# A change to a kernel

A Trainium2 kernel in raw Bass. Each change is traced through the code before it is run; then its result is given, and at the end why.

## The inputs

From the reference program:

~~~python
D_MODEL = 1024
BATCH = 1
SEQ = 512
DEPTH = 2
CHUNK = 64
D_MIX = D_MODEL
CONV_CH = D_MIX // 4
CONV_WIDTH = 31
HEAD_DIM = 64
N_Q_HEADS = (D_MIX // 2) // HEAD_DIM
N_KV_HEADS = 2
Q_PER_KV = N_Q_HEADS // N_KV_HEADS
ATTN_WIDTH = N_Q_HEADS * HEAD_DIM
KV_WIDTH = N_KV_HEADS * HEAD_DIM
WINDOW = 128
WINDOW_CHUNKS = WINDOW // CHUNK
ROPE_THETA = 500000.0
ROPE_DIM = HEAD_DIM // 4
GMLP_WIDTH = D_MIX // 4
GMLP_HEADS = 4
GMLP_HEAD_DIM = GMLP_WIDTH // GMLP_HEADS
GMLP_BLOCK = 128
OFF_CONV = 0
OFF_Q = OFF_CONV + 2 * CONV_CH
OFF_K = OFF_Q + ATTN_WIDTH
OFF_V = OFF_K + KV_WIDTH
OFF_GMLP = OFF_V + KV_WIDTH
D_IN = OFF_GMLP + 2 * GMLP_WIDTH
N_EXPERTS = 16
N_GROUPS = 4
EXPERTS_PER_GROUP = N_EXPERTS // N_GROUPS
TOP_K = 2
D_EXPERT = D_MODEL // 2
LN_EPS = 1e-5
DN_ALPHA = (2 * DEPTH) ** 0.25
DN_BETA = (8 * DEPTH) ** -0.25
kernel_name = 'hybrid_conv_swa_gmlp_moe_block'
_drawn_inputs = setup_inputs
def setup_inputs(seed: int = 0) -> dict:
    key = jax.random.key(seed)
    ks = jax.random.split(key, 24)
    f32 = jnp.float32
    def nrm(k, shape, scale):
        return jax.random.normal(k, shape, f32) * scale
    return {
        'x': nrm(ks[0], (BATCH, SEQ, D_MODEL), 1.0),
        'w_in': nrm(ks[1], (DEPTH, D_MODEL, D_IN), D_MODEL ** -0.5),
        'b_in': nrm(ks[2], (DEPTH, D_IN), 0.02),
        'conv_w': nrm(ks[3], (DEPTH, CONV_WIDTH, CONV_CH), CONV_WIDTH ** -0.5),
        'conv_b': nrm(ks[4], (DEPTH, CONV_CH), 0.02),
        'conv_ln_g': 1.0 + nrm(ks[5], (DEPTH, CONV_CH), 0.02),
        'conv_ln_b': nrm(ks[6], (DEPTH, CONV_CH), 0.02),
        'attn_sinks': nrm(ks[7], (DEPTH, N_Q_HEADS), 0.5),
        'gmlp_ln_g': 1.0 + nrm(ks[8], (DEPTH, GMLP_WIDTH), 0.02),
        'gmlp_ln_b': nrm(ks[9], (DEPTH, GMLP_WIDTH), 0.02),
        'gmlp_w_s': nrm(ks[10], (DEPTH, GMLP_HEADS, GMLP_BLOCK, GMLP_BLOCK), GMLP_BLOCK ** -0.5),
        'gmlp_b_s': 1.0 + nrm(ks[11], (DEPTH, GMLP_HEADS, GMLP_BLOCK), 0.02),
        'w_out': nrm(ks[12], (DEPTH, D_MIX, D_MODEL), (D_MIX ** -0.5) * DN_BETA),
        'b_out': nrm(ks[13], (DEPTH, D_MODEL), 0.02),
        'ln_mix_g': 1.0 + nrm(ks[14], (DEPTH, D_MODEL), 0.02),
        'ln_mix_b': nrm(ks[15], (DEPTH, D_MODEL), 0.02),
        'w_router': nrm(ks[16], (D_MODEL, N_EXPERTS), D_MODEL ** -0.5),
        'router_bias': nrm(ks[17], (N_EXPERTS,), 0.01),
        'exp_w_gate': nrm(ks[18], (DEPTH, N_EXPERTS, D_MODEL, D_EXPERT), D_MODEL ** -0.5),
        'exp_w_up': nrm(ks[19], (DEPTH, N_EXPERTS, D_MODEL, D_EXPERT), D_MODEL ** -0.5),
        'exp_w_down': nrm(ks[20], (DEPTH, N_EXPERTS, D_EXPERT, D_MODEL), (D_EXPERT ** -0.5) * DN_BETA),
        'ln_ffn_g': 1.0 + nrm(ks[21], (DEPTH, D_MODEL), 0.02),
        'ln_ffn_b': nrm(ks[22], (DEPTH, D_MODEL), 0.02),
    }
def setup_inputs(seed=0):
    import zlib
    import numpy as np
    out = dict(_drawn_inputs(seed))
    spreads = {}
    factors = {'conv_b': 3.059,
     'conv_ln_g': 4.06,
     'conv_ln_b': 5.261,
     'attn_sinks': 29.626,
     'gmlp_ln_g': 5.831,
     'gmlp_ln_b': 7.469,
     'gmlp_b_s': 5.387}
    for name, (base, spread) in spreads.items():
        noise = np.random.default_rng([zlib.crc32(name.encode()), seed]).standard_normal(out[name].shape)
        drawn = base * np.exp(spread * noise) if base else spread * noise
        out[name] = __import__('jax').numpy.asarray(drawn.astype(out[name].dtype))
    for name, factor in factors.items():
        out[name] = (out[name] * factor).astype(out[name].dtype)
    return out
~~~

## The kernel

This version passes the check below. Parts that the changes do not touch are left out, as marked.

~~~python
from contextlib import ExitStack
import numpy as np
import concourse.bass as bass
from concourse import mybir
F32 = mybir.dt.float32
BF16 = mybir.dt.bfloat16
I32 = mybir.dt.int32
F32R = mybir.dt.float32r
ALU = mybir.AluOpType
ACT = mybir.ActivationFunctionType
AX = mybir.AxisListType
P = 128
D = 1024
KD = D // P
T = 512
TT = T // P
DEPTH = 2
# ... lines 18 to 27 left out
E = 16
# ... lines 29 to 33 left out
ALPHA = (2 * DEPTH) ** 0.25
PIECE = 256
NPIECE = D_IN // PIECE
MAXCH = 48
# ... lines 38 to 40 left out
K_ID, K_IOTA, K_KE, K_KG, K_DEST = 0, 128, 256, 272, 276
NCONST = 284
# ... lines 43 to 47 left out
PIECES = NPIECE + 4
PIECE_FREE = {3: 3, 4: 4, 5: 6, 6: 8, 7: 10, 8: 12, 9: 14}
HALVES = 6
SLOTS = 3
POOL_HALF = 5
def build(nc, a):
    ctx = ExitStack()
    with ctx:
        def sem(name):
            return ctx.enter_context(nc.semaphore(name))
# ... lines 58 to 60 left out
        wh = [sb(f"wh{i}", [P, 2048], F32R) for i in range(SLOTS)]
        wl = [sb(f"wl{i}", [P, 2048], F32R) for i in range(SLOTS)]
        xTh = sb("xTh", [P, KD * T], F32R)
        xTl = sb("xTl", [P, KD * T], F32R)
        xtok = sb("xtok", [P, TT, D])
# ... lines 66 to 69 left out
        xg, ysb, sg = moemem[:, 0:1024], moemem[:, 1024:2048], moemem[:, 2048:2560]
# ... lines 71 to 73 left out
        rows3 = slot[0][0][:, 0:3072].rearrange("p (r n) -> p r n", r=3)
# ... lines 75 to 78 left out
        ycomb = [slot[0][1 + i // 2][:, 2048 * (i % 2):2048 * (i % 2) + 2048].rearrange("p (r n) -> p r n", r=2)
# ... lines 80 to 84 left out
        wraw = [slot[1][0][:, 2048 * i:2048 * i + 2048] for i in range(2)]
# ... lines 86 to 96 left out
        cst = sb("cst", [P, NCONST])
        col = sb("col", [P, NCOL])
        wr = sb("wr", [P, KD, E])
        ident = cst[:, K_ID:K_ID + P]
# ... lines 101 to 104 left out
        small = sb("small", [P, 160])
        startf = sb("startf", [P, DEPTH, E + 1])
        starti = sb("starti", [P, DEPTH * (E + 1)], I32)
        toki = sb("toki", [P, MAXCH], I32)
        dsti = sb("dsti", [P, MAXCH], I32)
        gatef = sb("gatef", [P, MAXCH])
# ... lines 111 to 114 left out
        eps = small[:, 0:1]
        mhalf = small[:, 1:5]
        bn6 = small[:, 8:20]
        mv = small[:, 20:28]
# ... lines 119 to 124 stand in the diff
        lg, ex, sel, smk, key, oh1, oh2, kk = (
            scr[:, 64 * i:64 * i + 64].rearrange("p (j e) -> p j e", j=TT) for i in range(8))
        pr = scr[:, 512:608].rearrange("p (g m) -> p g m", m=6)
# ... lines 128 to 135 left out
        tabf = scr[:, 752:752 + MAXCH]
        tab2 = scr[:, 800:800 + MAXCH]
        hotA = scr[:, 1024:2048].rearrange("p (q s) -> p q s", q=8)
        lgT = scr[0:E, 1024:1536]
        hotB = scr[:, 2048:2048 + 8 * 2 * MAXCH].rearrange("p (q v c) -> p q v c", q=8, v=2)
        wrp = [x[:, 0:KD * E].rearrange("p (k e) -> p k e", k=KD) for x in (wh[0], wl[0])]
        bank = [ctx.enter_context(nc.psum_tensor(f"bank{i}", [P, 512], F32)) for i in range(8)]
        x1d = [nc.dram_tensor(f"x1_rows{l}", [T, D], F32, kind="Internal").ap() for l in range(DEPTH)]
        yd = [nc.dram_tensor(f"y_rows{l}", [2 * T, D], F32, kind="Internal").ap() for l in range(DEPTH)]
        const_in, ones_set = sem("const_in"), sem("ones_set")
        col_in, mixc_in, row_in, gm_in = sem("col_in"), sem("mixc_in"), sem("row_in"), sem("gm_in")
        xT_in = [sem(f"xT_in{i}") for i in range(4)]
        xtok_in, wr_in = sem("xtok_in"), sem("wr_in")
        wraw_in = [sem(f"wraw_in{i}") for i in range(2)]
        rows_in = sem("rows_in")
        wexp_in = [[sem(f"{n}_in{r}") for n in ("gate", "up", "down")] for r in range(2)]
        dve_chain, pool_chain = sem("dve_chain"), sem("pool_chain")
        xT_high, xT_low = sem("xT_high"), sem("xT_low")
        piece_high, piece_low, last_low = sem("piece_high"), sem("piece_low"), sem("last_low")
        proj_done = sem("proj_done")
        proj_act, proj_dve = sem("proj_act"), sem("proj_dve")
        sig_set, glu_read, rot_done, rot_used = sem("sig_set"), sem("glu_read"), sem("rot_done"), sem("rot_used")
        odd_taps, odd_copied, conv_acc, mean_done, cen_set, sq_set, var_done, cvar_set, crs_set, diag_set, spread_done = (
            sem(n) for n in ("odd_taps", "odd_copied", "conv_acc", "mean_done", "cen_set", "sq_set", "var_done",
                             "cvar_set", "crs_set", "diag_set", "spread_done"))
        conv_norm, conv_raw, conv_high, conv_low = (
            sem(n) for n in ("conv_norm", "conv_raw", "conv_high", "conv_low"))
        v_turned, v_set, voff_in = sem("v_turned"), sem("v_set"), sem("voff_in")
        gv_turned, gvar_set, grstd_set, gvh_set, gvn_set, gm_done, gm_raw, gm_high, gm_low = (
            sem(n) for n in ("gv_turned", "gvar_set", "grstd_set", "gvh_set", "gvn_set", "gm_done",
                             "gm_raw", "gm_high", "gm_low"))
        ws_zeroed = sem("ws_zeroed")
        mask_set, s_done, s_max, p_done, pn_done, pt_done, pt_act, pt_dve, o_done, o_high, o_low = (
            sem(n) for n in ("mask_set", "s_done", "s_max", "p_done", "pn_done", "pt_done", "pt_act", "pt_dve",
                             "o_done", "o_high", "o_low"))
        xb_done, op_quarter, op_half, op_done = sem("xb_done"), sem("op_quarter"), sem("op_half"), sem("op_done")
        ln_var, ln_rstd, ln_norm, ln_scaled, ln_out = (
            sem(n) for n in ("ln_var", "ln_rstd", "ln_norm", "ln_scaled", "ln_out"))
        x1_stored, tr_done, tr_high, tr_low = sem("x1_stored"), sem("tr_done"), sem("tr_high"), sem("tr_low")
        wr_high, wr_low = sem("wr_high"), sem("wr_low")
        lgT_done, lgT_set = sem("lgT_done"), sem("lgT_set")
        lg_done, rt_sub, rt_exp, rt_sel, rk_done, rt_hot, tab_done, tab_set = (
            sem(n) for n in ("lg_done", "rt_sub", "rt_exp", "rt_sel", "rk_done", "rt_hot", "tab_done", "tab_set"))
        idx_set, gathered, dst_set = sem("idx_set"), sem("gathered"), sem("dst_set")
        gather_sent, scatter_sent = sem("gather_sent"), sem("scatter_sent")
        cur_set, scattered = sem("cur_set"), sem("scattered")
        xg_turned, xgT_high, xgT_low = sem("xg_turned"), sem("xgT_high"), sem("xgT_low")
        half_high, half_low, half_low_pool, half_used = (
            sem(n) for n in ("half_high", "half_low", "half_low_pool", "half_used"))
        split_done = [sem(f"{n}_split") for n in ("gate", "up", "down")]
        he_first = sem("he_first")
# ... lines 187 to 193 stand in the diff
            return eng.value_load(starti[0:1, bass.ds(l * (E + 1) + e, 1)], min_val=0, max_val=MAXCH - 1)
        def chunk_loops(eng, l, body):
            with eng.Fori(0, E // 2) as pair:
                starts = [first_chunk(eng, l, 2 * pair + r) for r in range(2)]
                for r in range(2):
                    if r == 1:
                        starts.append(first_chunk(eng, l, 2 * pair + 2))
# ... lines 201 to 207 stand in the diff
            return c * HALVES + (2 * (piece + 1) + SLOTS - HALVES * back)
        def lows_done(c, i):
            return c * (HALVES - 1) + (i + 1 if i < POOL_HALF else i)
        @block.sync
        def _(sp):
# ... lines 213 to 222 left out
            def load_piece(l, q):
                n = PIECES * l + q
# ... lines 225 to 229 left out
                dst = wraw[n % 2].rearrange("p (k n) -> p k n", n=src.shape[2])
                sp.dma_start(dst, src).then_inc(wraw_in[n % 2], 16)
            def load_expert(l, e, r, piece):
                w = a[("exp_w_gate", "exp_w_up", "exp_w_down")[piece]]
                k = KF if piece == 2 else KD
# ... lines 235 to 248 stand in the diff
                    sp.dma_start(xraw[:, 0:2, :], a["x_t"][0:256, :].rearrange("(k p) t -> p k t", p=P))\
                      .then_inc(xT_in[0], 16)
# ... lines 251 to 255 left out
                    sp.dma_start(cst[:, :], a["const"]).then_inc(const_in, 16)
                    mix_params(l)
                else:
                    sp.dma_start(col[:, :], a["cols"][l]).then_inc(col_in, 16)
# ... lines 260 to 271 stand in the diff
                sp.wait_ge(s_done, TT * (l + 1))
                sp.wait_ge(gm_done, 2 * (l + 1))
                sp.dma_start(rows3, a["rows_mix"][l].partition_broadcast(P)).then_inc(rows_in, 16)
# ... lines 275 to 282 left out
                sp.wait_ge(last_low, l + 1)
                sp.wait_ge(piece_low, (PIECES - 1) * (l + 1))
                load_expert(l, 1, 1, 0)
                sp.wait_ge(ln_out, TT * (2 * l + 1))
                load_expert(l, 0, 0, 0)
                sp.wait_ge(tab_set, l + 1)
                sp.wait_ge(xg_turned, first_chunk(sp, l, 0) * 2 + 2 * (l + 1))
                load_expert(l, 1, 1, 2)
                with sp.Fori(1, E // 2) as pair:
                    for r in range(2):
                        e = 2 * pair + r
                        done = first_chunk(sp, l, e - 1)
                        for piece in range(3):
                            sp.wait_ge(split_done[piece], done)
                            load_expert(l, e, r, piece)
                sp.wait_ge(split_done[0], first_chunk(sp, l, E - 1))
                sp.dma_start(rows3[:, 0:2, :], a["rows_ffn"][l].partition_broadcast(P)).then_inc(rows_in, 16)
                if l + 1 == DEPTH:
                    load_choices(l)
            for j in range(TT):
                sp.wait_ge(ln_out, TT * (2 * DEPTH - 1) + j + 1)
                sp.dma_start(a["out"][P * j:P * j + P, :], xtok[:, j, :]).then_inc(out_stored, 16)
            sp.wait_ge(out_stored, 16 * TT)
        @block.tensor
        def _(pe):
            def product(out, xs, ws, first, last):
                for n, (i, k) in enumerate(((0, 0), (1, 0), (0, 1))):
                    mm = pe.matmul(out, xs[i], ws[k], start=(first and n == 0), stop=(last and n == 2))
                return mm
            def project(l):
                task = [0]
                def channels(q, m, part=None):
                    t = task[0]
                    c = slice(0, T) if part is None else slice(T // 2 * part, T // 2 * part + T // 2)
                    if t >= 4 and t - 2 in PROJ_ACT:
                        pe.wait_ge(proj_act, l * len(PROJ_ACT) + PROJ_ACT.index(t - 2) + 1)
                    elif t >= 4:
                        pe.wait_ge(proj_dve, l * len(PROJ_DVE) + PROJ_DVE.index(t - 2) + 1)
                    pe.wait_ge(piece_low, (PIECES - 1) * l + q + 1)
                    n = (PIECES * l + q) % SLOTS
                    w = [x[:, :].rearrange("p (k n) -> p k n", k=KD) for x in (wh[n], wl[n])]
                    for k in range(KD):
                        if l == 0 and t == 0 and k % 2 == 0:
                            pe.wait_ge(xT_low, k // 2 + 1)
                        mm = product(bank[t if t < 4 else t % 2][:, c], [w[i][:, k, P * m:P * m + P] for i in range(2)],
# ... lines 328 to 343 left out
                else:
# ... lines 345 to 347 left out
                    for part in range(2):
                        task[0] = 0
                        pe.wait_ge(tr_low, 2 * TT * q + 4 * (part + 1))
# ... lines 351 to 382 left out
            def turn_values(l):
                if l == 0:
                    pe.wait_ge(const_in, 16)
                pe.wait_ge(proj_act, l * len(PROJ_ACT) + PROJ_ACT.index(9) + 1)
# ... lines 387 to 390 left out
            def turn_gates(l):
                pe.wait_ge(proj_act, l * len(PROJ_ACT) + PROJ_ACT.index(11) + 1)
# ... lines 393 to 460 left out
            def spatial(l, m):
# ... lines 462 to 466 left out
                for j in range(TT):
                    for g in range(2):
                        h = 2 * m + g
                        mm = pe.matmul(bank[2][64 * g:64 * g + 64, P * j:P * j + P], gv[:, j, 64 * h:64 * h + 64],
                                       wsT[:, h, :], start=True, stop=True)
                mm.then_inc(gm_done, 1)
            def out_weights(l, q):
                s = (PIECES * l + q) % SLOTS
                return [x[:, :].rearrange("p (k n) -> p k n", k=4) for x in (wh[s], wl[s])]
            def out_rows(l, n, j, lo, hi):
                for k in range(lo, hi):
                    q = NPIECE + 2 * n + k // 4
                    if k % 4 == 0 and q < PIECES - 1:
                        pe.wait_ge(piece_low, (PIECES - 1) * l + q + 1)
                    elif k % 4 == 0:
                        pe.wait_ge(last_low, l + 1)
# ... lines 483 to 496 left out
            def out_second(l):
# ... lines 498 to 500 left out
                for j in range(TT):
                    out_rows(l, 1, j, 0, KD).then_inc(op_done, 1)
                    if j >= 2:
# ... lines 504 to 511 stand in the diff
                mm.then_inc(tr_done, 1)
            def logits(l):
                pe.wait_ge(tr_low, 2 * TT * (2 * l + 1))
# ... lines 515 to 520 left out
                for j in range(TT):
                    mm = pe.transpose(bank[1][:, E * j:E * j + E], lgT[:, P * j:P * j + P], ident[0:E, 0:E])
# ... lines 523 to 552 left out
            def widen(c, i):
                piece, _, s = halves(i)
# ... lines 555 to 566 left out
                mm.then_inc(half_used, 1)
            def narrow(l, c, i):
# ... lines 569 to 583 left out
                mm.then_inc(half_used, 1)
            def chunk(l, c):
# ... lines 586 to 594 left out
                turn_gathered(c + 1, l, 1)
                pe.wait_ge(he_set, c + 2)
                turn_hidden(1)
# ... lines 598 to 603 stand in the diff
                attend(l, 0)
                turn_probs(l, 1)
                scores(l, 3)
# ... lines 607 to 622 left out
                pe.wait_ge(tab_set, l + 1)
                pe.sem_inc(he_turned, 2)
                for i in range(2):
# ... lines 626 to 631 stand in the diff
                return col[:, C_BIN + i:C_BIN + i + 1]
            def tile(l, t):
                act.wait_ge(proj_done, PROJ * l + t + 1)
                return bank[t if t < 4 else t % 2][:, :]
            def piece(l, q):
                n = PIECES * l + q
                act.wait_ge(wraw_in[n % 2], 16 * (n // 2 + 1))
                if q in PIECE_FREE:
                    act.wait_ge(proj_done, PROJ * l + PIECE_FREE[q])
                elif q == PIECES - 1:
                    act.wait_ge(op_quarter, l + 1)
                act.activation(wh[n % SLOTS][:, :], wraw[n % 2], ACT.Copy).then_inc(piece_high, 1)
            def project(l):
                if l == 0:
                    piece(l, 0)
                    for i in range(4):
                        act.wait_ge(xT_in[i], 16)
                        act.activation(xparts[0][:, 2 * i:2 * i + 2, :], xraw[:, 2 * i:2 * i + 2, :], ACT.Copy)\
                           .then_inc(xT_high, 1)
                    piece(l, 1)
                act.wait_ge(col_in, 16 * (l + 1))
                for m in range(2):
                    if l == 0 and m == 1:
                        piece(l, 2)
# ... lines 656 to 659 left out
                piece(l, 3)
                for m in range(4):
                    if m == 0:
                        piece(l, 4)
# ... lines 664 to 693 left out
            def odd_copy(l, m):
                act.wait_ge(odd_taps, 2 * l + m + 1)
                act.activation(cv[:, m, :], bank[7 - 4 * m][:, :], ACT.Copy).then_inc(odd_copied, 1)
# ... lines 697 to 705 left out
            def conv_split(l):
                act.wait_ge(proj_done, PROJ * (l + 1))
                for m in range(2):
                    act.wait_ge(conv_raw, 2 * l + m + 1)
                    act.activation(xparts[0][:, m, :], cv[:, m, :], ACT.Copy).then_inc(conv_high, 1)
            def gm_split(l, m):
                act.wait_ge(gm_raw, 2 * l + m + 1)
                act.activation(xparts[0][:, 6 + m, :], gmr[:, m, :], ACT.Copy).then_inc(gm_high, 1)
# ... lines 714 to 731 left out
            def heads_high(l, b):
                n = TT * l + b
                act.wait_ge(o_done, n + 1)
                act.activation(xparts[0][:, 2:6, P * b:P * b + P].rearrange("p m (c q) -> p m c q", c=2),
                               bank[3][:, :].rearrange("p (c m q) -> p m c q", c=2, m=4), ACT.Copy).then_inc(o_high, 1)
            def columns_high(q, j):
                act.wait_ge(tr_done, TT * q + j + 1)
                for i in range(2):
                    act.activation(xparts[0][:, 4 * i:4 * i + 4, P * j:P * j + P],
                                   turned(q, j, i)[:, :].rearrange("p (k t) -> p k t", k=4), ACT.Copy)\
                       .then_inc(tr_high, 1)
            def scaled(q, j):
                act.wait_ge(ln_rstd, TT * q + j + 1)
                act.wait_ge(ln_norm, TT * q + j + 1)
                act.activation(xtok[:, j, :], xtok[:, j, :], ACT.Copy, scale=rstd[:, j:j + 1]).then_inc(ln_scaled, 1)
# ... lines 747 to 751 left out
            def result(c, l, back):
                act.wait_ge(half_used, halves_done(c, 2, back))
                act.wait_ge(cur_set, c + (l + 2 - back))
                act.activation(ysb[:, 0:512], bank[5][:, :], ACT.Copy, scale=gate_cur[:, :])
                act.activation(ysb[:, 512:1024], bank[6][:, :], ACT.Copy, scale=gate_cur[:, :]).then_inc(y_set, 1)
            def half_high_part(c, i, l, pair, r):
# ... lines 758 to 760 left out
                act.wait_ge(half_used, c * HALVES + (i + 1))
                act.activation(wh[s][:, :], slot[r][p][:, cols], ACT.Copy).then_inc(half_high, 1)
            def gathered_high(c, l, i):
                act.wait_ge(xg_turned, c * 2 + (2 * l + 1 + i))
                act.activation(xgT[0][:, 4 * i:4 * i + 4, :], bank[2 + i][:, :].rearrange("p (k t) -> p k t", k=4),
                               ACT.Copy).then_inc(xgT_high, 1)
            def chunk(l, c, pair, r):
                act.wait_ge(half_used, halves_done(c, 1, 1))
# ... lines 769 to 778 left out
                act.wait_ge(half_used, halves_done(c, 0))
                act.wait_ge(he_turned, c * 2 + 2 * (l + 1))
                act.activation(sg, bank[0][:, :], ACT.Silu).then_inc(sg_set, 1)
                half_high_part(c, 5, l, pair, r)
            act.sem_inc(sg_set, 1)
            for l in range(DEPTH):
# ... lines 785 to 794 left out
                piece(l, PIECES - 1)
                scaled(2 * l, 0)
                scaled(2 * l, 1)
                columns_high(2 * l, 0)
                scaled(2 * l, 2)
                act.wait_ge(op_done, TT * (l + 1))
                act.wait_ge(wr_in, 16)
                act.activation(wrp[0], wr[:, :, :], ACT.Copy).then_inc(wr_high, 1)
                for j in range(1, TT):
                    columns_high(2 * l, j)
                act.activation(idle[:, :], eps, ACT.Exp)
                act.wait_ge(lgT_done, l + 1)
                act.activation(lgT, bank[0][0:E, :], ACT.Copy).then_inc(lgT_set, 1)
# ... lines 808 to 810 left out
                act.wait_ge(tab_set, l + 1)
                chunk_loops(act, l, lambda c, pair, r: chunk(l, c, pair, r))
# ... lines 813 to 825 stand in the diff
            def link(x):
                chain[0] += 1
                x.then_inc(dve_chain, 1)
                dve.wait_ge(dve_chain, chain[0])
            def norm_stats(src, j, halves):
                for i, s in enumerate(src):
                    link(dve.bn_stats(bn6[:, 6 * i:6 * i + 6], s))
                link(dve.bn_aggr(mv[:, 2 * j:2 * j + 2], bn6[:, 0:6 * halves]))
            def low(out, src, high):
                return dve.tensor_tensor(out, src, high.bitcast(F32), ALU.subtract)
            def rope(l, n, x):
                dve.wait_ge(rot_done, 5 * l + n + 1)
                dve.wait_ge(mixc_in, 16 * (l + 1))
                link(dve.tensor_tensor(tmp[:, 0:T], bank[4 + n % 2][:, :], sinT, ALU.mult))
                link(dve.tensor_tensor(x, x, cosT, ALU.mult))
                link(dve.tensor_tensor(x, x, tmp[:, 0:T], ALU.add))
# ... lines 842 to 866 left out
            def join_taps(l, m):
                dve.wait_ge(odd_copied, 2 * l + m + 1)
                dve.tensor_tensor(cv[:, m, :], bank[6 - 4 * m][:, :], cv[:, m, :], ALU.add).then_inc(conv_acc, 1)
# ... lines 870 to 881 left out
            def softmax_norm(l, b):
# ... lines 883 to 887 left out
                dve.tensor_tensor(Pm[i], Pm[i], ssum[i].unsqueeze(2).broadcast_to([P, NQ, P]), ALU.mult).then_inc(pn_done, 1)
# ... lines 889 to 894 left out
            def gmlp(l, m):
# ... lines 896 to 898 left out
                link(dve.tensor_tensor(gmr[:, m, :].rearrange("p (j i) -> p j i", j=TT), ps, bc, ALU.add))
                dve.tensor_tensor(gmr[:, m, :], gmr[:, m, :], u[:, m, :], ALU.mult).then_inc(gm_raw, 1)
            def conv_lows(l):
                for m in range(2):
                    dve.wait_ge(conv_high, 2 * l + m + 1)
                    low(xparts[1][:, m, :], cv[:, m, :], xparts[0][:, m, :]).then_inc(conv_low, 1)
            def gm_lows(l, m):
                dve.wait_ge(gm_high, 2 * l + m + 1)
                low(xparts[1][:, 6 + m, :], gmr[:, m, :], xparts[0][:, 6 + m, :]).then_inc(gm_low, 1)
            def heads_low(l, b):
                dve.wait_ge(o_high, TT * l + b + 1)
                h, w = (x[:, 2:6, P * b:P * b + P].rearrange("p m (c q) -> p m c q", c=2) for x in xparts)
                low(w, bank[3][:, :].rearrange("p (c m q) -> p m c q", c=2, m=4), h).then_inc(o_low, 1)
            def columns_low(q, j):
                for i in range(2):
                    dve.wait_ge(tr_high, 2 * (TT * q + j) + i + 1)
                    h, w = (x[:, 4 * i:4 * i + 4, P * j:P * j + P] for x in xparts)
                    low(w, turned(q, j, i)[:, :].rearrange("p (k t) -> p k t", k=4), h).then_inc(tr_low, 1)
            def piece_lows(l, q):
                n = PIECES * l + q
                dve.wait_ge(piece_high, n + 1)
                low(wl[n % SLOTS][:, :], wraw[n % 2], wh[n % SLOTS][:, :]).then_inc(piece_low, 1)
# ... lines 921 to 934 stand in the diff
                    link(dve.bn_aggr(mv[:, 2 * j:2 * j + 2], bnm[j]))
                link(dve.tensor_scalar(ve[:, j:j + 1], mv[:, 2 * j + 1:2 * j + 2], EPS, None, ALU.add))
                dve.sem_inc(ln_var, 1)
            def add_mix(l, j, n):
                x = xtok[:, j, 512 * n:512 * n + 512]
                link(dve.tensor_tensor(x, x, bank[4 * n + j][:, :], ALU.add))
                link(dve.bn_stats(bnm[j][:, 6 * n:6 * n + 6], x))
            def norm_out(l, j, ffn):
                q = TT * (2 * l + ffn) + j
                dve.wait_ge(ln_rstd, q + 1)
                dve.wait_ge(ln_norm, q + 1)
# ... lines 946 to 963 stand in the diff
                dve.wait_ge(lg_done, l + 1)
                ps = bank[1][:, 0:TT * E].rearrange("p (j e) -> p j e", j=TT)
                top, tot, s1, s2, m1, m2 = r4
                link(dve.tensor_reduce(top, ps, AX.X, ALU.max))
                link(dve.tensor_tensor(lg, ps, bc3(top, E), ALU.subtract))
                dve.sem_inc(rt_sub, 1)
                dve.wait_ge(rt_exp, l + 1)
                link(dve.tensor_reduce(tot, ex, AX.X, ALU.add))
                link(dve.reciprocal(tot, tot))
                link(dve.tensor_tensor(ex, ex, bc3(tot, E), ALU.mult))
                rb = col[:, C_RB:C_RB + E].unsqueeze(1).broadcast_to([P, TT, E])
                link(dve.tensor_tensor(sel, ex, rb, ALU.add))
                s4 = sel.rearrange("p j (g m) -> p (j g) m", g=G)
                dve.tensor_tensor(pr[:, :, 0:3], s4[:, :, 0:3], s4[:, :, 1:4], ALU.add)
                dve.tensor_tensor(pr[:, :, 3:5], s4[:, :, 0:2], s4[:, :, 2:4], ALU.add)
                link(dve.tensor_tensor(pr[:, :, 5:6], s4[:, :, 0:1], s4[:, :, 3:4], ALU.add))
                link(dve.tensor_reduce(gsc.rearrange("p j g -> p (j g)"), pr, AX.X, ALU.max))
                def first_max(hot, vals, keys, width, m):
                    link(dve.tensor_reduce(m, vals, AX.X, ALU.max))
                    link(dve.tensor_tensor(hot, vals, bc3(m, width), ALU.is_equal))
# ... lines 984 to 1030 left out
                iota = cst[:, K_IOTA:K_IOTA + P]
# ... lines 1032 to 1046 left out
            def hidden(c):
                dve.wait_ge(half_used, halves_done(c, 1))
                dve.wait_ge(sg_set, c + 2)
                dve.tensor_tensor(sg[:, 0:256], bank[1][:, 0:256], sg[:, 0:256], ALU.mult).then_inc(he_first, 1)
                dve.tensor_tensor(sg[:, 256:512], bank[1][:, 256:512], sg[:, 256:512], ALU.mult).then_inc(he_set, 1)
# ... lines 1052 to 1055 left out
            def half_low_part(c, i, r):
                p, cols, s = halves(i)
                dve.wait_ge(half_high, c * HALVES + (i + 1))
                low(wl[s][:, :], slot[r][p][:, cols], wh[s][:, :]).then_inc(half_low, 1)
                if i in (1, 3):
                    dve.wait_ge(half_low, lows_done(c, i))
                    dve.sem_inc(split_done[p], 1)
# ... lines 1063 to 1080 left out
            dve.wait_ge(piece_high, 1)
            low(wl[0][:, :], wraw[0], wh[0][:, :]).then_inc(piece_low, 1)
# ... lines 1083 to 1086 left out
            for l in range(DEPTH):
# ... lines 1088 to 1114 left out
                for m in range(2):
                    dve.tensor_tensor(cv[:, m, :], cv[:, m, :], bank[7][:, :], ALU.subtract).then_inc(cen_set, 1)
# ... lines 1117 to 1120 left out
                dve.tensor_scalar(cve, bank[7][:, 0:TT], EPS, None, ALU.add).then_inc(cvar_set, 1)
# ... lines 1122 to 1138 left out
                for m in range(2):
                    dve.tensor_tensor(cv[:, m, :], cv[:, m, :], bank[7][:, :], ALU.mult).then_inc(conv_norm, 1)
# ... lines 1141 to 1153 left out
                gmlp(l, 1)
                gm_lows(l, 1)
                copy_turned(l, 3)
                heads_low(l, 3)
                dve.wait_ge(piece_high, PIECES * (l + 1))
                n = PIECES * (l + 1) - 1
                low(wl[n % SLOTS][:, :], wraw[n % 2], wh[n % SLOTS][:, :]).then_inc(last_low, 1)
                for j in range(TT):
# ... lines 1162 to 1168 stand in the diff
                    columns_low(2 * l, j)
                route(l)
                chunk_loops(dve, l, lambda c, pair, r: chunk(l, c, pair, r))
# ... lines 1172 to 1183 stand in the diff
            def link(x):
                chain[0] += 1
                x.then_inc(pool_chain, 1)
                pool.wait_ge(pool_chain, chain[0])
            def piece_lows(l, q):
                n = PIECES * l + q
                pool.wait_ge(piece_high, n + 1)
                pool.tensor_tensor(wl[n % SLOTS][:, :], wraw[n % 2], wh[n % SLOTS][:, :].bitcast(F32), ALU.subtract)\
# ... lines 1192 to 1210 stand in the diff
                    pool.wait_ge(piece_low, (PIECES - 1) * (l + 1) + 2)
                    piece_lows(l + 1, 2)
            def store(to, q, j):
                pool.wait_ge(ln_out, TT * q + j + 1)
                return pool.dma_start(to[P * j:P * j + P, :], xtok[:, j, :])
            def gather(c, l):
                pool.tensor_copy(gather_idx[:, :], toki[:, bass.ds(c, 1)]).then_inc(idx_set, 1)
                pool.wait_ge(idx_set, c + (l + 1))
                pool.sem_inc(gather_sent, 1)
                pool.indirect_dma_start(xg, None, x1d[l], bass.IndirectOffsetOnAxis(ap=gather_idx[:, :], axis=0),
                                        bounds_check=T - 1, oob_is_err=False).then_inc(gathered, 16)
            def scatter(c, l, back):
                pool.wait_ge(dst_set, c + (l + 2 - back))
                pool.wait_ge(y_set, c + (l + 2 - back))
                pool.sem_inc(scatter_sent, 1)
                pool.indirect_dma_start(yd[l], bass.IndirectOffsetOnAxis(ap=scatter_idx[:, :], axis=0), ysb, None,
                                        bounds_check=2 * T - 1, oob_is_err=False).then_inc(scattered, 16)
            def chunk(l, c, r):
# ... lines 1229 to 1231 left out
                scatter(c, l, 1)
                p, cols, s = halves(POOL_HALF)
                pool.wait_ge(half_high, c * HALVES + (POOL_HALF + 1))
                pool.tensor_tensor(wl[s][:, :], slot[r][p][:, cols], wh[s][:, :].bitcast(F32), ALU.subtract)\
                    .then_inc(half_low_pool, 1)
# ... lines 1237 to 1243 stand in the diff
            for l in range(DEPTH):
                if l == 0:
                    pool.wait_ge(piece_low, 1)
# ... lines 1247 to 1257 left out
                for j in range(TT):
                    link(pool.tensor_scalar(xtok[:, j, :], xtok[:, j, :], ALPHA, None, ALU.mult))
# ... lines 1260 to 1265 left out
                for i, op in ((0, ALU.mult), (1, ALU.add)):
# ... lines 1267 to 1270 left out
                pool.wait_ge(rows_in, 32 * l + 16)
                for j in range(TT):
# ... lines 1273 to 1284 stand in the diff
    m = np.zeros((P, NMIX), np.float32)
    p = np.arange(P)
    half = ROPE // 2
    c[:, K_ID:K_ID + P] = np.eye(P)
    c[:, K_IOTA:K_IOTA + P] = p[None, :]
# ... lines 1290 to 1346 left out
~~~

## The check

Each version is built for the chip and then run in the instruction-level simulator with its race detector on. The run must end, and the outputs must be finite and agree with the reference within bounds. A version can fail by a data race, a semaphore race, a deadlock, NaN or inf, wrong values, a read of memory that it has not written, or a refusal by the build. The simulator fills memory that was never written with NaN and refuses most reads of bytes that still belong to an earlier tile.

## Change 1, to the kernel above

~~~diff
--- before.py
+++ after.py
@@ -119,6 +119,8 @@
         ve = small[:, 28:32]
         rstd = small[:, 32:36]
         cve, crs = small[:, 36:40], small[:, 40:44]
+        last_tok = small[:, 44:45]
+        last_hot = sg
         bnm = [small[:, 112 + 12 * j:124 + 12 * j] for j in range(TT)]
         smax, snmax, ses, ssum = ([small[:, 48 + 32 * b + 8 * i:56 + 32 * b + 8 * i] for b in range(2)]
                                   for i in range(4))
@@ -187,7 +189,8 @@
         sg_set, he_set, he_turned, heT_high, heT_low, y_set = (
             sem(n) for n in ("sg_set", "he_set", "he_turned", "heT_high", "heT_low", "y_set"))
         y_in = [sem(f"y_in{i}") for i in range(TT)]
-        y_joined = [sem(f"y_joined{i}") for i in range(1, TT)]
+        y_joined = [sem(f"y_joined{i}") for i in range(2, TT)]
+        y_zeroed, xc_set, last_set, y_added = sem("y_zeroed"), sem("xc_set"), sem("last_set"), sem("y_added")
         out_stored = sem("out_stored")
         block = ctx.enter_context(nc.Block())
         def first_chunk(eng, l, e):
@@ -201,7 +204,9 @@
                     with eng.Fori(starts[r], starts[r + 1]) as c:
                         body(c, pair, r)
         def turned(q, j, i):
-            return bank[4 + 2 * (j % 2) + i] if q % 2 else bank[4 * i + j]
+            return bank[2 * j + i] if q % 2 else bank[4 * i + j]
+        def shifted(l, ffn):
+            return (0, 2) if ffn and l + 1 < DEPTH else (0, 1, 2)
         def halves(i):
             return i // 2, slice(2048 * (i % 2), 2048 * (i % 2) + 2048), i % SLOTS
         def halves_done(c, piece, back=0):
@@ -235,14 +240,19 @@
                 sp.dma_start(slot[r][piece][:, :].rearrange("p (k n) -> p k n", k=k), w[bass.ds(l * E + e, 1), :, :]
                              .rearrange("o (k p) n -> p (o k) n", p=P)).then_inc(wexp_in[r][piece], 16)
             def load_choices(l):
-                end = first_chunk(sp, l, E)
-                sp.wait_ge(split_done[1], end)
-                sp.wait_ge(split_done[2], end)
-                sp.wait_ge(scattered, (end + (l + 1)) * 16)
+                last = first_chunk(sp, l, E - 1)
+                sp.wait_ge(split_done[1], last)
+                sp.wait_ge(split_done[2], last)
+                sp.wait_ge(scattered, first_chunk(sp, l, E) * 16)
                 y = yd[l].rearrange("(r j p) n -> j p r n", r=2, p=P)
                 for j in range(TT):
-                    n = 1 if j else 2
+                    n = 1 if j >= 2 else 2
                     sp.dma_start(ycomb[j][:, 0:n, :], y[j][:, 0:n, :]).then_inc(y_in[j], 16)
+            def zero_choices():
+                sp.wait_ge(pool_chain, 1)
+                for l in range(DEPTH):
+                    for r in range(8):
+                        sp.dma_start(yd[l][P * r:P * r + P, :], xg).then_inc(y_zeroed, 16)
             for l in range(DEPTH):
                 if l == 0:
                     load_piece(l, 0)
@@ -260,12 +270,14 @@
                     sp.wait_ge(split_done[0], first_chunk(sp, l - 1, E))
                     load_piece(l, 0)
                     load_piece(l, 1)
+                    load_choices(l - 1)
                     sp.wait_ge(split_done[2], first_chunk(sp, l - 1, E))
                     mix_params(l)
-                    load_choices(l - 1)
                 for q in range(2, PIECES):
                     sp.wait_ge(piece_low, (PIECES - 1) * l + q - 1)
                     load_piece(l, q)
+                    if q == 9 and l == 0:
+                        zero_choices()
                     if q == 4 and l == 0:
                         sp.dma_start(wr[:, :, :], a["w_router"].rearrange("(k p) e -> p k e", p=P)).then_inc(wr_in, 16)
                         sp.dma_start(xtok[:, :, :], a["x"].rearrange("(j p) n -> p j n", p=P)).then_inc(xtok_in, 16)
@@ -504,8 +516,6 @@
                         turn(2 * l, j - 2)
             def turn(q, j):
                 pe.wait_ge(ln_out, TT * q + j + 1)
-                if q % 2 and j >= 2:
-                    pe.wait_ge(tr_low, 2 * (TT * q + j - 1))
                 for k in range(KD):
                     mm = pe.transpose(turned(q, j, k // 4)[:, P * (k % 4):P * (k % 4) + P],
                                       xtok[:, j, P * k:P * k + P], ident)
@@ -598,6 +608,16 @@
                 pe.wait_ge(y_set, c + (l + 1))
                 narrow(l, c, 4)
                 narrow(l, c, 5)
+            def add_choices(l, j, end):
+                pe.wait_ge(xc_set, TT * l + j + 1)
+                for h in range(2):
+                    pe.matmul(bank[2 * j + h][:, :], ident, xtok[:, j, 512 * h:512 * h + 512], start=True, stop=False)
+                pe.wait_ge(last_set, l + 1)
+                pe.wait_ge(y_set, end + (l + 1))
+                for h in range(2):
+                    mm = pe.matmul(bank[2 * j + h][:, :], last_hot[:, P * j:P * j + P], ysb[:, 512 * h:512 * h + 512],
+                                   start=False, stop=True)
+                mm.then_inc(y_added, 1)
             pe.sem_inc(half_used, SLOTS)
             for l in range(DEPTH):
                 project(l)
@@ -626,6 +646,9 @@
                     turn_gathered(first_chunk(pe, l, 0), l, i)
                 with pe.Fori(first_chunk(pe, l, 0), first_chunk(pe, l, E)) as c:
                     chunk(l, c)
+                end = first_chunk(pe, l, E)
+                for j in range(TT):
+                    add_choices(l, j, end)
         @block.scalar
         def _(act):
             def bias(i):
@@ -813,13 +836,23 @@
                 end = first_chunk(act, l, E)
                 for i in range(2):
                     hidden_high(end, l, i)
+                if l + 1 < DEPTH:
+                    act.wait_ge(half_used, halves_done(end, 1, 1))
+                    piece(l + 1, 0)
+                    act.wait_ge(half_used, halves_done(end, 1, 1) + 1)
+                    piece(l + 1, 1)
                 result(end, l, 1)
                 if l + 1 < DEPTH:
-                    for n in range(2):
-                        piece(l + 1, n)
-                    for j in range(TT):
-                        columns_high(2 * l + 1, j)
+                    scaled(2 * l + 1, 0)
+                    columns_high(2 * l + 1, 0)
+                    columns_high(2 * l + 1, 1)
+                    scaled(2 * l + 1, 2)
+                    columns_high(2 * l + 1, 2)
+                    columns_high(2 * l + 1, 3)
                     piece(l + 1, 2)
+                else:
+                    for j in range(TT - 1):
+                        scaled(2 * l + 1, j)
         @block.vector
         def _(dve):
             chain = [0]
@@ -921,14 +954,8 @@
             def norm_in(l, j, ffn):
                 q = 2 * l + ffn
                 if ffn:
-                    dve.wait_ge(y_in[j], 16 * (l + 1))
-                    if j:
-                        dve.wait_ge(y_joined[j - 1], 16 * (l + 1))
-                    link(dve.scalar_tensor_tensor(xtok[:, j, :], xtok[:, j, :], ALPHA, ycomb[j][:, 0, :],
-                                                  ALU.mult, ALU.add))
-                    if j == 0:
-                        link(dve.tensor_tensor(xtok[:, j, :], xtok[:, j, :], ycomb[0][:, 1, :], ALU.add))
-                    norm_stats([xtok[:, j, 0:512], xtok[:, j, 512:1024]], j, 2)
+                    dve.wait_ge(y_added, TT * l + j + 1)
+                    norm_stats([bank[2 * j][:, :], bank[2 * j + 1][:, :]], j, 2)
                 else:
                     dve.wait_ge(op_done, TT * l + j + 1)
                     add_mix(l, j, 1)
@@ -946,18 +973,42 @@
                 dve.wait_ge(ln_out, q)
                 dve.scalar_tensor_tensor(xtok[:, j, :], xtok[:, j, :], rstd[:, j:j + 1], rows3[:, 1 if ffn else 2, :],
                                          ALU.mult, ALU.add).then_inc(ln_out, 1)
-            def norm(l, ffn):
-                dve.wait_ge(rows_in, 32 * l + (32 if ffn else 16))
-                for j in range(TT):
-                    norm_in(l, j, ffn)
+            def join(l, j):
+                dve.wait_ge(y_in[j], 16 * (l + 1))
+                if j >= 2:
+                    dve.wait_ge(y_joined[j - 2], 16 * (l + 1))
+                x = dve.scalar_tensor_tensor(xtok[:, j, :], xtok[:, j, :], ALPHA, ycomb[j][:, 0, :], ALU.mult, ALU.add)
+                if j < 2:
+                    link(x)
+                    x = dve.tensor_tensor(xtok[:, j, :], xtok[:, j, :], ycomb[j][:, 1, :], ALU.add)
+                x.then_inc(xc_set, 1)
+            def hot_last(l):
+                at = dve.value_load(starti[0:1, bass.ds(l * (E + 1) + E, 1)], min_val=1, max_val=MAXCH - 1)
+                link(dve.tensor_copy(last_tok, toki[:, bass.ds(at - 1, 1)]))
+                iota = cst[:, K_IOTA:K_IOTA + P]
+                for j in range(TT):
+                    x = dve.tensor_scalar(last_hot[:, P * j:P * j + P], iota, float(P * j), last_tok,
+                                          ALU.add, ALU.is_equal)
+                x.then_inc(last_set, 1)
+            def norm_mix(l):
+                dve.wait_ge(rows_in, 32 * l + 16)
+                for j in range(TT):
+                    norm_in(l, j, 0)
                     dve.scalar_tensor_tensor(xtok[:, j, :], xtok[:, j, :], mv[:, 2 * j:2 * j + 1],
-                                             rows3[:, 0 if ffn else 1, :], ALU.subtract, ALU.mult).then_inc(ln_norm, 1)
-                    if ffn or j == TT - 1:
-                        norm_out(l, j, ffn)
-                    if ffn and l + 1 < DEPTH and j >= 1:
-                        columns_low(2 * l + 1, j - 1)
-                    if not ffn and j >= 2:
+                                             rows3[:, 1, :], ALU.subtract, ALU.mult).then_inc(ln_norm, 1)
+                    if j == TT - 1:
+                        norm_out(l, j, 0)
+                    if j >= 2:
                         columns_low(2 * l, j - 2)
+            def norm_ffn(l, j):
+                norm_in(l, j, 1)
+                for h in range(2):
+                    c = slice(512 * h, 512 * h + 512)
+                    x = dve.scalar_tensor_tensor(xtok[:, j, c], bank[2 * j + h][:, :], mv[:, 2 * j:2 * j + 1],
+                                                 rows3[:, 0, c], ALU.subtract, ALU.mult)
+                x.then_inc(ln_norm, 1)
+                if j not in shifted(l, 1):
+                    norm_out(l, j, 1)
             def bc3(x, n):
                 return x.unsqueeze(2).broadcast_to([P, x.shape[1], n])
             def route(l):
@@ -1162,7 +1213,7 @@
                     dve.wait_ge(xb_done, TT * l + j + 1)
                     dve.wait_ge(op_half, TT * l + j + 1)
                     add_mix(l, j, 0)
-                norm(l, 0)
+                norm_mix(l)
                 dve.wait_ge(wr_high, l + 1)
                 low(wrp[1], wr[:, :, :], wrp[0]).then_inc(wr_low, 1)
                 for j in range(2, TT):
@@ -1172,12 +1223,25 @@
                 end = first_chunk(dve, l, E)
                 for i in range(2):
                     hidden_low(end, l, i)
+                hot_last(l)
+                join(l, 0)
                 if l + 1 < DEPTH:
                     for q in range(2):
                         piece_lows(l + 1, q)
-                norm(l, 1)
+                dve.wait_ge(rows_in, 32 * l + 32)
+                join(l, 1)
+                join(l, 2)
+                norm_ffn(l, 0)
+                join(l, 3)
+                norm_ffn(l, 1)
                 if l + 1 < DEPTH:
-                    columns_low(2 * l + 1, TT - 1)
+                    columns_low(2 * l + 1, 0)
+                    columns_low(2 * l + 1, 1)
+                norm_ffn(l, 2)
+                norm_ffn(l, 3)
+                if l + 1 < DEPTH:
+                    columns_low(2 * l + 1, 2)
+                    columns_low(2 * l + 1, 3)
         @block.gpsimd
         def _(pool):
             chain = [0]
@@ -1192,19 +1256,32 @@
                     .then_inc(piece_low, 1)
             def join_choices(l):
                 y = yd[l].rearrange("(r j p) n -> j p r n", r=2, p=P)
-                for j in range(1, TT):
+                for j in range(2, TT):
                     pool.wait_ge(y_in[j], 16 * (l + 1))
-                    pool.dma_start(ycomb[j][:, 0, :], y[j][:, 1, :], accum_op=ALU.add).then_inc(y_joined[j - 1], 16)
+                    pool.dma_start(ycomb[j][:, 0, :], y[j][:, 1, :], accum_op=ALU.add).then_inc(y_joined[j - 2], 16)
             def norm(l, ffn):
                 q = 2 * l + ffn
                 if ffn:
                     join_choices(l)
-                for j in range(TT):
+                before = l * (len(shifted(0, 0)) + len(shifted(0, 1))) + (len(shifted(l, 0)) if ffn else 0)
+                def spread_of(j):
                     pool.wait_ge(ln_var, TT * q + j + 1)
                     pool.tensor_tensor(rstd[:, j:j + 1], ve[:, j:j + 1], mhalf[:, 0:1], ALU.pow).then_inc(ln_rstd, 1)
-                    if not ffn and j < TT - 1:
-                        pool.wait_ge(ln_scaled, (TT - 1) * l + j + 1)
-                        pool.tensor_tensor(xtok[:, j, :], xtok[:, j, :], rows3[:, 2, :], ALU.add).then_inc(ln_out, 1)
+                def shift(j):
+                    if j in shifted(l, ffn):
+                        pool.wait_ge(ln_scaled, before + shifted(l, ffn).index(j) + 1)
+                        if ffn and j > 0:
+                            pool.wait_ge(ln_out, TT * q + j)
+                        pool.tensor_tensor(xtok[:, j, :], xtok[:, j, :], rows3[:, 1 if ffn else 2, :], ALU.add)\
+                            .then_inc(ln_out, 1)
+                if ffn:
+                    spread_of(0)
+                for j in range(TT):
+                    if not ffn:
+                        spread_of(j)
+                    elif j + 1 < TT:
+                        spread_of(j + 1)
+                    shift(j)
                     if not ffn:
                         store(x1d[l], q, j).then_inc(x1_stored, 16)
                 if ffn and l + 1 < DEPTH:
@@ -1237,7 +1314,7 @@
                 pool.wait_ge(half_low_pool, c + 1)
                 pool.wait_ge(half_low, lows_done(c, HALVES - 1))
                 pool.sem_inc(split_done[p], 1)
-                pool.wait_ge(scattered, (c + (l + 1)) * 16)
+                pool.wait_ge(scattered, (c + 1) * 16)
                 pool.tensor_copy(gate_cur[:, :], gatef[:, bass.ds(c, 1)]).then_inc(cur_set, 1)
                 pool.tensor_copy(scatter_idx[:, :], dsti[:, bass.ds(c, 1)]).then_inc(dst_set, 1)
             link(pool.memset(xg, 0.0))
@@ -1273,12 +1350,13 @@
                     pool.tensor_tensor(xtok[:, j, :], xtok[:, j, :], rows3[:, 0, :], ALU.add).then_inc(xb_done, 1)
                 norm(l, 0)
                 pool.wait_ge(x1_stored, 16 * TT * (l + 1))
+                if l == 0:
+                    pool.wait_ge(y_zeroed, 16 * 8 * DEPTH)
                 pool.wait_ge(tab_set, l + 1)
                 pool.memset(gate_cur[:, :], 1.0).then_inc(cur_set, 1)
                 pool.memset(scatter_idx[:, :], OOB).then_inc(dst_set, 1)
                 gather(first_chunk(pool, l, 0), l)
                 chunk_loops(pool, l, lambda c, pair, r: chunk(l, c, r))
-                scatter(first_chunk(pool, l, E), l, 1)
                 norm(l, 1)
 def constants():
     c = np.zeros((P, NCONST), np.float32)
~~~

### Trace

1. Hunks in order.
 - `small`: `last_tok` takes column 44; `last_hot` aliases `sg`.
 - Semaphores: `y_joined` shrinks to j=2,3; `y_zeroed, xc_set, last_set, y_added` are new.
 - `turned` uses banks 2j+i for odd q; `shifted` is new.
 - SP: `load_choices` waits for less and moves earlier; `zero_choices` zeroes `yd` from `xg`.
 - PE: `turn` loses a `tr_low` wait; `add_choices` accumulates x and the last chunk's y in banks 0 to 7.
 - ACT: `piece(l + 1, 0)` and `piece(l + 1, 1)` move ahead of `result(end, l, 1)`, with two new `half_used` waits; `scaled` now serves the ffn norm.
 - DVE: `join`, `hot_last`, `norm_mix`, `norm_ffn`.
 - Pool: `shift`/`spread_of`, a `y_zeroed` wait, the `scattered` count becomes c+1, and the final `scatter` goes.

2. `small[:, 44:45]`: `crs` ends at 44 and `smax` starts at 48, so nothing printed overlaps. Lines 111 to 114 are left out.

3. `zero_choices`: does it read `xg` before it is written? `link(pool.memset(xg, 0.0))` is Pool's first link, so `pool_chain` 1 is that memset. Sixteen DMAs add 16 each, 256 in all, and Pool waits `16 * 8 * DEPTH` = 256 before the first gather or scatter. That wait closes both the overwriting of `xg` and the order of zeros against scatters. PIECES is 7+4 = 11, so q==9 does occur.

4. Scatter counts. Each chunk now sends one scatter and no layer sends a final one. After chunk c the total is c+1, matching `pool.wait_ge(scattered, (c + 1) * 16)`; SP waits end*16. `scatter_sent` also loses one per layer. Any waiter on it is in left-out lines, so nothing is concluded there.

5. `load_choices` fills `ycomb`, which lies in slot[0][1] and slot[0][2]. Expert 14 is the last user of slot[0], and `split_done[1]` and `split_done[2]` are awaited to first_chunk(E-1). That covers its chunks, provided expert 14 has any.

6. `add_choices`. Banks 0 and 1 are first written after `xc_set`, which follows DVE's `hidden_low(end, l, i)`, so the gate and up products have been read. Banks 5 and 6 are read by `result`; j=2 comes after the `y_set` wait of j=0, whose target end+l+1 is met by the final `result`. The two halves use separate banks, start=True then start=False, so accumulation is sound. Operands are fp32 in SBUF and the output is 512 columns, one bank.

7. `last_hot` over `sg`: does PE still read `sg`? `hidden_low(end, l, 1)` follows ACT's `hidden_high`, which is assumed to follow the last `turn_hidden`, as `he_turned` counts indicate; its body is left out. The column used is end-1, the last chunk, and iota+128j matches token numbers.

8. The removed final `scatter` also removed a Pool wait on `y_set` before layer 1's `memset(gate_cur)`. `spread_of` waits `ln_var`, which follows `y_added`, which follows PE's `y_set` wait. The order remains.

9. ACT's moved pieces. `piece(l, q)` writes `wh[n % SLOTS]` with `n = PIECES * l + q`. For l+1 = 1: q=0 gives n=11, slot 11 % 3 = 2; q=1 gives n=12, slot 0. Which expert halves still use those slots? `halves(i)` gives i % 3: half 3 slot 0, half 4 slot 1, half 5 slot 2.

10. What do the waits guarantee? `halves_done(end, 1, 1)` = 6·end + (4+3-6) = 6·end+1. `half_used` starts at 3 and gains 6 per chunk (one per `widen` or `narrow`). With k halves of the last chunk used it stands at 3+6(end-1)+k = 6·end-3+k. Hence 6·end+1 means k=4: halves 0 to 3 are used, halves 4 and 5 possibly not. The check on that formula is `result`: halves_done(end,2,1) = 6·end+3, k=6, everything used. It agrees.

11. So after the first wait ACT runs `piece(l + 1, 0)` into `wh[2]` while k may be 4. PE's `narrow(l, c, 5)` of the last chunk reads `wh[2]`, where `half_high_part(c, 5, ...)` put the high part. The wait would suit slot 0, then slot 1 after the `+ 1`; the actual slots are 2, then 0. The second wait, k=5, covers half 4 only and comes after the bad write anyway.

12. Is there another order? `piece` itself waits `wraw_in`; q=0 is not in `PIECE_FREE` and is not PIECES-1. `wraw_in` follows `load_piece(1, 0)`, which SP issues after `split_done[0]` reaches end. That only means piece 0 of the last chunk was split, long before `narrow`. The earlier ACT `hidden_high(end)` waits on PE's transposes, which precede `narrow`. Nothing makes ACT wait for half 5. In the old order `result` did, with 6·end+3 awaited first.

13. The low side follows. DVE's `piece_lows(l + 1, 0)` waits `piece_high` n+1 = 12 and writes `wl[2]`. Apart from DVE's own chain, its predecessors `hot_last` and `join(l, 0)` wait only on `y_in[0]`, which does not depend on the final `narrow`. PE's third product term in `narrow(5)` reads `wl[2]`, so that pair is unordered too.

14. Timing: ACT needs `heT_high` done, and PE must still see `heT_low` and run half 4 and half 5, so the write can start before PE has finished them. Engines run independently apart from semaphores, as the Trainium skill's overview of the architecture states. Slot 0 for q=1 is free at k=4, so that write is harmless.

15. Remaining places. `turned` with banks 2j+i: PE `turn` waits `ln_out`, which follows DVE's reads of those banks in `norm_ffn`, so dropping the `tr_low` wait is safe as each j has its own banks. `before` in Pool's `norm`: layer 0 mix 0, ffn 3; layer 1 mix 5, ffn 8. ACT's `scaled` gives 3+2+3+3, so the counts fit. `ln_out` order in layer 0 ffn: Pool 0, DVE 1 (waits q), Pool 2 (waits `TT * q + j`), DVE 3. It closes.

16. Forecast: the first fault is at the end of layer 0. ACT writes `wh[2]` for the next layer's piece 0 with only halves 0 to 3 known used, while PE's half 5 still reads `wh[2]`; `wl[2]` follows likewise. No semaphore orders the pair on any schedule, so the race detector should report it before wrong values are compared. The unseen `scatter_sent` waiter is a lesser doubt.

Verdict before the run: it fails with a data race (chance of passing: 6 in 100).

### Result

The version failed with a data race.

~~~text
RaceCondition: Single-core race (core 0)
WRITE(wh2) without proper synchronization with prior op READ(wh2) which is Pool instruction #145, but this WRITE is only synchronized with Pool instructions through #142.
Prior Instruction I-5664 :  PL TensorTensor wait:S[half_high]>=R[Pool_tmp_5661] out=[dt.float32r@wl2_set:[[2048, 128], [1, 2048]]] in=[dt.float32@w_down1_set+2048:[[4096, 128], [1, 2048]], dt.float32@wh2_set:[[2048, 128], [1, 2048]]] op=AluOpType.subtract  update:S[half_low_pool]++1
Current Instruction I-3230 : ACT Activation wait:S[wraw_in1]>=96 out=[dt.float32r@wh2_set:[[2048, 128], [1, 2048]]] in=[dt.float32@w_gate1_set+2048:[[4096, 128], [1, 2048]], 0, 1, 0] func=ActivationFunctionType.Copy  update:S[piece_high]++1
~~~

## Trying a fix

Steps 9 to 12 found this fault: the current instruction is `piece(1, 0)`, n=11, waiting on `wraw_in1` for 96 and writing `wh2` at four used halves. The reader named is Pool's half 5 low, which precedes `narrow(l, c, 5)`. ACT must await all six halves.

~~~diff
--- before.py
+++ after.py
@@ -838,7 +838,6 @@
                     hidden_high(end, l, i)
                 if l + 1 < DEPTH:
-                    act.wait_ge(half_used, halves_done(end, 1, 1))
+                    act.wait_ge(half_used, halves_done(end, 2, 1))
                     piece(l + 1, 0)
-                    act.wait_ge(half_used, halves_done(end, 1, 1) + 1)
                     piece(l + 1, 1)
                 result(end, l, 1)
~~~

The new target 6·end+3 needs the last `narrow`, which likely waits for Pool's low because it reads `wl2`. It therefore orders the writes to `wh2` and, through `piece_high`, to `wl2`; slot 0 is free already. No deadlock is added: the last `narrow` needs only `y_set` from an earlier `result`. The pieces still precede the final `result`. The risk left is a hidden fault in layer 1, such as an unseen `scatter_sent` count. Chance of passing: 77 in 100.

The patched version passed the check.

The pass confirms the cause: the write to `wh[2]` needed all six halves. It does not show which left-out wait carries Pool's read to `half_used`, and the patched version was not run on a chip. The patch cures the fault. It gives up overlap of `piece(l + 1, 0)` with halves 4 and 5 and of `piece(l + 1, 1)` with half 5; they still precede `result`. Another way would be to give the two pieces, on all engines, the slots that the two waits release. That Pool's low "precedes" `narrow` guessed at left-out lines. "needs only `y_set`" is false: `pe.wait_ge(he_set, c + 2)` stands too.

## Why change 1 failed

The rule behind the message: a write must be ordered, through semaphores, after every earlier read of the same bytes by another engine. Before the change the final `result` ran first on ACT, and its waits, `halves_done(end, 2, 1)` = 6·end+3 among them, protected the slot.

A chip would be exposed too (not run): the Trainium skill's architecture overview says engines run in parallel and unsynchronised access to the same memory is a real hazard. A write that came before Pool's subtract had finished reading would corrupt half 5's low part.

The trace in hindsight. The forecast was right. Steps 9 to 11 decided it, and their arithmetic holds on a recount. The trace named PE's `narrow` as the reader of `wh[2]`; the message names Pool's subtract for the same half, which the trace did not list, but the write and the missing order are the same. Its second pair, DVE's write of `wl[2]` in step 13, is likely real though not named by the message; in the patched version that write follows the new wait through `piece_high`. Steps 7 and 12 rested on left-out bodies, and step 4 left the `scatter_sent` waiter open; the patched version's pass shows no check failing there.

To carry over. When work is moved ahead of an instruction whose wait covered it, compute which ring slot each moved write hits and which slot the new wait value actually releases, and list every engine that reads that slot.
